# A change to a kernel

A Trainium2 kernel in Tile. Each change is traced through the code before it is run; then its result is given, and at the end why.

## The inputs

From the reference program:

~~~python
D_MODEL = 1024
BATCH = 1
SEQ = 512
DEPTH = 1
GRID_W = 64
HEAD_DIM = 64
A_HEADS = D_MODEL // (2 * HEAD_DIM)
A_KV_HEADS = A_HEADS // 4
A_WINDOW = 128
A_BLOCK = 128
B_HEADS = D_MODEL // (2 * HEAD_DIM)
B_KH_MAX = 8
B_KW = 16
D_FF = 4 * D_MODEL
EPS = 1e-6
A_WIDTH = A_HEADS * HEAD_DIM
A_KV_WIDTH = A_KV_HEADS * HEAD_DIM
B_WIDTH = B_HEADS * HEAD_DIM
IN_WIDTH = A_WIDTH + 2 * A_KV_WIDTH + 3 * B_WIDTH + 2 * D_MODEL
DEPTH_2 = 2
N_Q_HEADS = 8
N_KV_HEADS = 2
GQA_GROUP = N_Q_HEADS // N_KV_HEADS
ATTN_WIDTH = N_Q_HEADS * HEAD_DIM
KV_WIDTH = N_KV_HEADS * HEAD_DIM
N_CONV_GROUPS = 8
CONV_WIDTH = N_CONV_GROUPS * HEAD_DIM
MIX_WIDTH = ATTN_WIDTH + CONV_WIDTH
CONV_K = 3
WINDOW = 128
BLOCK = 128
D_FF_2 = 2816
NORM_EPS = 1e-6
Q_END = ATTN_WIDTH
K_END = Q_END + KV_WIDTH
V_END = K_END + KV_WIDTH
CB_END = V_END + CONV_WIDTH
CC_END = CB_END + CONV_WIDTH
CH_END = CC_END + CONV_WIDTH
IN_WIDTH_2 = CH_END
_drawn_inputs = setup_inputs
def setup_inputs(seed=0):
    out = dict(first_inputs(seed))
    for name, value in second_inputs(seed + 1).items():
        if name != "x":
            out[name + "_2"] = value
    return out
def setup_inputs(seed=0):
    import zlib
    import numpy as np
    out = dict(_drawn_inputs(seed))
    spreads = {}
    factors = {'norm_mix': 5.75,
     'b_gate': 21.407,
     'sink': 8.0,
     'rpb': 4.143,
     'attn_sink_2': 3.43,
     'norm_mlp': 6.297}
    for name, (base, spread) in spreads.items():
        noise = np.random.default_rng([zlib.crc32(name.encode()), seed]).standard_normal(out[name].shape)
        drawn = base * np.exp(spread * noise) if base else spread * noise
        out[name] = __import__('jax').numpy.asarray(drawn.astype(out[name].dtype))
    for name, factor in factors.items():
        out[name] = (out[name] * factor).astype(out[name].dtype)
    return out
~~~

## The kernel

This version passes the check below. Parts that the changes do not touch are left out, as marked.

~~~python
from contextlib import ExitStack
import numpy as np
import concourse.bass as bass
import concourse.tile as tile
from concourse import mybir
from concourse._compat import with_exitstack
F32 = mybir.dt.float32
F32R = mybir.dt.float32r
AF = mybir.ActivationFunctionType
ALU = mybir.AluOpType
PSUM = bass.MemoryType.PSUM
P = 128
S = 512
H = S // 2
D = 1024
KC = D // P
# ... lines 17 to 19 left out
QS = HD ** -0.5
UNIT = 1024
RAW_BUFS = 5
# ... lines 23 to 28 stand in the diff
VEC = {v: i for i, v in enumerate(VEC_NAMES)}
V_BG = 8 * len(VEC_NAMES)
V_CV = V_BG + 16
V_N = V_CV + 24
PRODUCTS = (1, 2, 6, 7, 5, 4, 3)
# ... lines 34 to 47 left out
    return [list(range(e - n, e)) for e, n in zip(ends, sizes)]
SLICES1 = cut([4, 4, 6, 6, 6, 6])
SLICES2 = cut([4, 6, 6, 6])
# ... lines 51 to 60 stand in the diff
        places, done = 3 * len(ps), 0
        for i, p in enumerate(ps):
            for j, group in enumerate(((1, 2), (6, 7), (5, 4))):
                steps += [("P", p, k) for k in group]
                upto = len(atoms) * (3 * i + j + 1) // places
                steps += atoms[done:upto]
                done = upto
            steps.append(("P", p, 3))
    s = len(slices) - 1
    steps += [("D", s, 0, 0), ("D", s, 1, 0)]
    for n in range(KC):
        steps += [("D", s, n, 1)] + ([("D", s, n + 2, 0)] if n + 2 < KC else [])
    return steps
def pairs1(ms):
    return [ms[i] for i in range(0, len(ms), 2)]
def pairs2(ms):
# ... lines 77 to 82 left out
def weight_plan():
    rows = np.arange(D)
# ... lines 85 to 87 left out
    def tile_(key, arr, layer, r, c, parts=(0, 1)):
        blocks[key] = (arr, layer, r, [c])
        items.extend((key, p) for p in parts)
    for key in MIX1_HEAD + FILL_AB + GB_ORDER:
# ... lines 92 to 94 left out
        elif kind == "qa":
# ... lines 96 to 102 left out
        for step in ffn_order(slices, pairs):
# ... lines 104 to 112 left out
    for l in range(2):
        for f in ("ffn1", "ffn2"):
# ... lines 115 to 122 left out
            for n in range(KC):
                tile_((l, "wo", n), "w_out_2", l, np.concatenate([attn_rows, 512 + half]), _block(0, n))
    units, where = [], {}
    for key, _ in items:
        if key in where:
            continue
        arr, layer, r, cols = blocks[key]
        if arr is None:
            where[key] = [(len(units), 0), (len(units) + 1, 0)]
            units += [[(name, layer, r, c)] for name, c in cols]
        else:
            w = len(r)
            last = units[-1] if units else None
            if last and not pair_unit(last, blocks) and sum(len(b[2]) for b in last) + w <= UNIT:
                where[key] = [(len(units) - 1, sum(len(b[2]) for b in last))]
                last.append((arr, layer, r, cols[0]))
            else:
                where[key] = [(len(units), 0)]
                units.append([(arr, layer, r, cols[0])])
# ... lines 142 to 150 left out
def mask_b():
    out = np.zeros((P, 2, 48), np.float32)
    for v, i in enumerate((0, 3)):
# ... lines 154 to 158 left out
    return out.reshape(P, 2 * 48)
@with_exitstack
def two_blocks(ctx, tc, plan, xT, wstream, vecs, sinks, rpb_g, dists, masks, outT):
    nc = tc.nc
    items, blocks, units, where = plan
    cst = ctx.enter_context(tc.tile_pool(name="cst", bufs=1))
    raw_p = ctx.enter_context(tc.tile_pool(name="raw", bufs=RAW_BUFS))
    wt_p = ctx.enter_context(tc.tile_pool(name="wt", bufs=RING))
    ft_p = ctx.enter_context(tc.tile_pool(name="ft", bufs=5))
    at_p = ctx.enter_context(tc.tile_pool(name="at", bufs=3))
    sm_p = ctx.enter_context(tc.tile_pool(name="sm", bufs=3))
    acc_p = ctx.enter_context(tc.tile_pool(name="acc", bufs=3, space=PSUM))
    y_p = ctx.enter_context(tc.tile_pool(name="yp", bufs=1, space=PSUM))
    sp_p = ctx.enter_context(tc.tile_pool(name="sp", bufs=2, space=PSUM))
    ctx.enter_context(tc.manual_schedule())
    xt = cst.tile([P, KC, S], F32, name="xt")
    x = [xt[:, n, :] for n in range(KC)]
    slot = [cst.tile([P, S], F32R, name=f"r{n}") for n in range(50)]
    pth = cst.tile([P, 768], F32R, name="pth")
    ptl = cst.tile([P, 768], F32R, name="ptl")
    slot += [pth[:, :S], ptl[:, :S]]
    inv = cst.tile([P, S], F32, name="inv")
    inv2 = cst.tile([P, S], F32, name="inv2")
    vec = cst.tile([P, V_N], F32, name="vec")
    ident = cst.tile([P, P], F32, name="ident")
    ones = cst.tile([P, P], F32, name="ones")
    onec = cst.tile([P, 1], F32, name="onec")
    dummy = cst.tile([P, 1], F32, name="dummy")
    epst = cst.tile([P, 1], F32, name="epst")
    dst = cst.tile([P, 640], F32, name="dst")
    msk = cst.tile([P, 2, 48, 1], F32, name="msk")
    snk = cst.tile([P, 3, 8], F32, name="snk")
    nsnk = cst.tile([P, 3, 8], F32, name="nsnk")
    hbg = cst.tile([P, 16], F32, name="hbg")
    gfg = cst.tile([P, KC], F32, name="gfg")
    sqa = inv
    free = list(range(16, 52))
    def take(n, late=False):
        ids = [i for i in free if i >= 28] if late else list(free)
        got = ids[:n]
        assert len(got) == n, "no free slot"
        for i in got:
            free.remove(i)
        return got
    def give(ids):
        free.extend(ids)
        free.sort()
    def pair_of(ids):
        return slot[ids[0]], slot[ids[1]]
    xh = [slot[2 * n] for n in range(KC)]
    xl = [slot[2 * n + 1] for n in range(KC)]
    xop = list(zip(xh, xl))
    xs = []
    for i in range(4):
        s = slot[7 * i:7 * i + 7]
        lo, hi = slice(0, H), slice(H, S)
        xs.append({"b11": (s[0][:, lo], s[1][:, lo]), "t1": (s[0][:, hi], s[1][:, hi]),
# ... lines 216 to 218 left out
    st = {"unit": 0, "split": 0, "next": 0, "off": 0}
    raw, ready, live, sums_of, uses, combined = {}, {}, set(), {}, {}, set()
    for key, _ in items:
        for u, _ in where[key]:
            uses[u] = uses.get(u, 0) + 1
    def load_unit():
        u = st["unit"]
        if u >= len(units):
            return
        st["unit"] += 1
        w = sum(len(b[2]) for b in units[u])
        r = raw_p.tile([P, UNIT], F32, tag="raw", name=f"raw{u}")
        src = wstream[st["off"]: st["off"] + P * w].rearrange("(p f) -> p f", p=P)
        st["off"] += P * w
        nc.sync.dma_start(r[:, :w], src)
        raw[u] = r
    def parts_of(key, part):
        nk = len(blocks[key][2]) // P
        h = nk // 2
        return (0, h) if part == 0 else (h, nk)
    def combine(idx):
        if idx >= len(items) or idx in combined:
            return
        combined.add(idx)
        key, part = items[idx]
        if key[1:2] == ("P",) and part in (6, 7, 3):
            ra, rb = raw[where[key][0][0]], raw[where[key][1][0]]
            a11, a12, a21, a22 = ra[:, :S], ra[:, S:], rb[:, :S], rb[:, S:]
# ... lines 247 to 252 left out
    def split_item(idx):
        key, part = items[idx]
# ... lines 255 to 275 left out
        for u, _ in where[key]:
            uses[u] -= 1
            if uses[u] == 0:
                raw.pop(u)
                freed.append(u)
        while freed and min(freed) == st["oldest"]:
            freed.remove(st["oldest"])
            st["oldest"] += 1
            load_unit()
    freed = []
    st["oldest"] = 0
    def split_to(idx):
        oldest = min(live) if live else st["next"]
        idx = min(idx, oldest + RING - 1, len(items) - 1)
        while st["split"] <= idx:
            split_item(st["split"])
            st["split"] += 1
    def item(key, part, ahead=None):
        idx = st["next"]
        assert items[idx] == (key, part), (items[idx], (key, part))
        live.add(idx)
        split_to(idx + (AHEAD if ahead is None else ahead))
        st["next"] += 1
        return idx
    def done(idx):
        live.discard(idx)
        ready.pop(idx)
    class hid_of:
        def __init__(self, hid, ms):
            self.hid, self.ms = hid, ms
        def __len__(self):
            return len(self.ms)
        def __getitem__(self, k):
            return pair_of(self.hid[self.ms[k]])
    class Tile:
        def __init__(self, key, opnd, pool=None):
# ... lines 312 to 318 stand in the diff
            for kc in order:
                part = 0 if kc < parts_of(self.key, 0)[1] else 1
                for p in range(part + 1):
                    if p not in self.got:
                        self.fetch(p)
                h, lo = ready[self.got[part]]
                k0, k1 = parts_of(self.key, part)
                c = slice((kc - k0) * P, (kc - k0) * P + P)
                hx, lx = self.opnd[kc]
                self.n += 1
                end = self.n == len(self.opnd)
                nc.tensor.matmul(self.ps, h[:, c], hx, start=(self.n == 1), stop=False)
                nc.tensor.matmul(self.ps, h[:, c], lx, start=False, stop=False)
                nc.tensor.matmul(self.ps, lo[:, c], hx, start=False, stop=end)
                self.left[part] -= 1
                if self.left[part] == 0:
                    done(self.got[part])
        def mm_part(self, part):
            k0, k1 = parts_of(self.key, part)
            self.mm(range(k0, k1))
    deferred, evacs, spaced = [], [], []
    def flush():
        todo, deferred[:] = deferred[:], []
        for f in todo:
            f()
    def evacuate():
# ... lines 345 to 354 stand in the diff
        def one():
            held["t"] = Tile(key, opnd)
            held["t"].mm_part(0)
        def two():
            held["t"].mm_part(1)
            flush()
            evacuate()
            evacs.append(lambda: evac(held["t"].ps))
        return [one, two]
    def linear2(keys, opnd, evs, order, late, after=None):
        n_e = len(order) - late
        t0 = Tile(keys[0], opnd)
        t0.mm(order[:n_e])
        t1 = Tile(keys[1], opnd)
        t1.mm(order[:n_e])
        if n_e:
            t0.mm(order[n_e:])
            t1.mm(order[n_e:])
        else:
            for t in (t0, t1):
                t.fetch(0)
                t.fetch(1)
            for kc in order:
                t0.mm([kc])
                t1.mm([kc])
        if after:
            second = after()
            t2 = Tile(keys[2], opnd)
            t2.mm(order[:3])
            second()
            evs[0](t0.ps)
            evs[1](t1.ps)
            t2.mm(order[3:])
            evs[2](t2.ps)
        else:
            evs[0](t0.ps)
            evs[1](t1.ps)
    def ft(name):
        return ft_p.tile([P, S], F32, tag="ft", name=name)
    def big(tag, name):
        return at_p.tile([P, 768], F32, tag=tag, name=name)
    def split_act(src, hi, lo):
        nc.scalar.copy(hi, src)
        nc.vector.tensor_tensor(lo, src, hi.bitcast(F32), ALU.subtract)
    def bank(name, wide=False):
        t = sp_p.tile([P, 1024], F32, tag="sp", name=name)
        return t if wide else t[:, :512]
# ... lines 402 to 420 stand in the diff
        add = squares(n, sqa, "a", adder=adder)
        nc.scalar.activation(xh[n], x[n], AF.Copy, scale=g)
# ... lines 423 to 429 stand in the diff
        g = gcols[:, n:n + 1]
        d = xs[n % 4]
# ... lines 432 to 438 stand in the diff
            u = ft(f"b11_{n}")
            nc.scalar.activation(u[:, lo], x[n][:, lo], AF.Copy, scale=g)
            nc.vector.scalar_tensor_tensor(t[:, lo], x[n][:, hi], g, u[:, lo], ALU.mult, ALU.subtract)
            nc.scalar.copy(s[0][:, lo], u[:, lo])
            nc.scalar.activation(t[:, hi], x[n][:, hi], AF.Copy, scale=g)
            nc.vector.tensor_tensor(s[1][:, lo], u[:, lo], s[0][:, lo].bitcast(F32), ALU.subtract)
            nc.scalar.copy(s[0][:, hi], t[:, lo])
            add = square()
            nc.vector.tensor_tensor(s[1][:, hi], t[:, lo], s[0][:, hi].bitcast(F32), ALU.subtract)
        else:
            t = ft(f"t23_{n}")
            u = ft(f"t4_{n}")
            nc.scalar.activation(s[2], x[n], AF.Copy, scale=g)
            nc.vector.scalar_tensor_tensor(t.rearrange("p (a q) -> p a q", a=2), x[n][:, None, hi].to_broadcast([P, 2, H]), g,
                                           xg.pop(n - 4).rearrange("p (a q) -> p a q", a=2), ALU.mult, ALU.subtract)
# ... lines 454 to 457 left out
            nc.vector.tensor_tensor(s[5], t, s[4].bitcast(F32), ALU.subtract)
            add = square()
            nc.vector.tensor_tensor(s[6][:, hi], u[:, lo], s[6][:, lo].bitcast(F32), ALU.subtract)
# ... lines 461 to 468 stand in the diff
            for i in range(4):
# ... lines 470 to 475 stand in the diff
        nc.vector.tensor_tensor(dg.rearrange("p (i t) -> p i t", i=4), ident[:, None, :].to_broadcast([P, 4, P]),
                                v4[:, :, None].to_broadcast([P, 4, P]), ALU.mult)
        return dg
    def spread(dg, sp):
        nc.tensor.matmul(sp, ones, dg, start=True, stop=True)
        return sp
    def make_inv(new_bank=bank, copy=True):
        vp = var_of(new_bank("varp"), "a")
        v4 = sm_p.tile([P, 4], F32, tag="v4", name="v4")
        nc.scalar.activation(v4, vp[:, 0:4], AF.Sqrt, bias=epst)
        nc.vector.reciprocal(v4, v4)
        dg = diagonal(v4)
        def second():
            sp = spread(dg, new_bank("spread"))
            if copy:
                nc.scalar.copy(inv, sp)
            return sp
        return second
    def preload(func):
        nc.scalar.activation(dummy, epst, func)
    def vcols(key):
        o = 8 * VEC[key]
        return vec[:, o:o + 8]
    def make_attention(kind, q, k, v, y, bias_of, sink_idx, band):
        def keys(i):
            return [i + b for b in band if 0 <= i + b < 4]
        state = {}
        def qk(s):
            c, i = divmod(s, 4)
            ks = keys(i)
            n = P * len(ks)
            sp = bank(f"s{kind}{s}", True).rearrange("p (g k) -> p g k", g=2)
# ... lines 508 to 510 left out
            for g in range(2):
                r = slice(HD * g, HD * g + HD)
                qs = slice(P * i, P * i + P)
                for j, (a, b) in enumerate(((qh, kh), (qh, kl), (ql, kh))):
                    nc.tensor.matmul(sp[:, g, :n], a[r, qs], b[r, sl], start=(j == 0), stop=(j == 2))
# ... lines 516 to 518 left out
            for g in range(2):
                nc.vector.tensor_tensor_reduce(
                    out=t[:, g, :n], in0=sp[:, g, :n], in1=bt[:, g, :n], scale=1.0, scalar=-3.0e38,
                    op0=ALU.add, op1=ALU.max, accum_out=mx[:, g:g + 1])
            nm = mx[:, 2:4]
            if sink_idx is None:
                nc.vector.tensor_scalar(nm, mx[:, 0:2], -1.0, None, ALU.mult)
            else:
# ... lines 527 to 529 left out
                nc.vector.tensor_tensor(mx[:, 4:6], nm, sv, ALU.add)
            state[s] = (t, mx, n, ks)
        def soft(s):
            t, mx, n, ks = state[s]
            if sink_idx is not None:
# ... lines 535 to 539 left out
            def rest():
                if sink_idx is not None:
                    nc.vector.tensor_tensor(den[:, 0:2], den[:, 0:2], mx[:, 6:8], ALU.add)
                nc.vector.reciprocal(den[:, 2:4], den[:, 0:2])
                for g in range(2):
                    nc.vector.tensor_scalar(t[:, g, :n], t[:, g, :n], den[:, 2 + g:3 + g], None, ALU.mult)
            return rest
        def tr(s):
            t, mx, n, ks = state[s]
            pp = bank(f"pt{kind}{s}", True)
            pv = pp.rearrange("p (j g q) -> p j g q", g=2, q=P)
            for j in range(len(ks)):
                for g in range(2):
                    nc.tensor.transpose(pv[:, j, g, :], t[:, g, P * j:P * j + P], ident)
            w = 256 * len(ks)
            split_act(pp[:, :w], pth[:, :w], ptl[:, :w])
            state[s] = ks
        def pv_(s):
            c, i = divmod(s, 4)
            ks = state.pop(s)
            if i == 0:
                evacuate()
                flush()
            vh, vl = v(c)
            if i % 2 == 0:
                state["y"] = bank_y(f"y{kind}{s}").rearrange("p (a g q) -> p a g q", a=2, g=2)
            yp = state["y"]
            last = len(ks) - 1
            for jj, j in enumerate(ks):
                blk = slice(P * j, P * j + P)
                pc = slice(256 * jj, 256 * jj + 256)
                out = yp[:, i % 2, :, :].rearrange("p g q -> p (g q)")
                nc.tensor.matmul(out, vh[:, blk], pth[:, pc], start=(jj == 0), stop=False)
                nc.tensor.matmul(out, vh[:, blk], ptl[:, pc], start=False, stop=False)
                nc.tensor.matmul(out, vl[:, blk], pth[:, pc], start=False, stop=(jj == last))
            if i % 2 == 1:
                y(c, i // 2, yp)
        return qk, soft, tr, pv_
    def run_attention(steps, fillers, needs, head=1):
        n = len(steps)
        slots = n + TR_LAG + 1
        hold = [50, 51]
        assert all(i in free for i in hold)
        free[:] = [i for i in free if i not in hold]
        total = sum(f[1] for f in fillers)
        parts, have, cost = [], set(), [0.0]
        queue = list(fillers)
        def fill():
            if not parts:
                key, c, make = queue.pop(0)
                fs = make()
                parts.extend((key if i == len(fs) - 1 else None, c / len(fs), f) for i, f in enumerate(fs))
            key, c, f = parts.pop(0)
            cost[0] += c
            f()
            have.add(key)
        def fill_to(share, slack):
            while (queue or parts) and cost[0] < total * share - slack:
                fill()
        for _ in range(2 * head):
            fill()
        total -= cost[0]
        cost[0] = 0.0
        for s in range(slots):
            if s < n:
                while not set(needs(s)) <= have:
                    fill()
                if needs(s):
                    evacuate()
                steps[s][0](steps[s][4])
            evacuate()
            if s > TR_LAG:
                k = s - TR_LAG - 1
                steps[k][3](steps[k][4])
            fill_to((s + 0.5) / slots, 0.45)
            if TR_LAG <= s < n + TR_LAG:
                steps[s - TR_LAG][2](steps[s - TR_LAG][4])
            if s < n:
                rest = steps[s][1](steps[s][4])
                split_to(st["next"] + 2)
                rest()
            fill_to((s + 1) / slots, 0.05)
        assert not queue and not parts
        evacuate()
        flush()
        give(hold)
    def scaled(ps, name, scale=1.0):
        t = ft(name)
        if scale == 1.0:
            nc.vector.tensor_tensor(t, ps, inv, ALU.mult)
        else:
            nc.vector.scalar_tensor_tensor(t, ps, scale, inv, ALU.mult, ALU.mult)
        return t
    def scaled_by_columns(ps, name, scale=1.0):
        t = ft(name)
        nc.vector.scalar_tensor_tensor(
            t.rearrange("p (c r) -> p r c", r=8), ps.rearrange("p (r c) -> p r c", r=8), scale,
            inv.rearrange("p (r c) -> p r c", r=8), ALU.mult, ALU.mult)
        return t
    def ev_split(ids, scale=1.0, turn=scaled):
        def f(ps):
            split_act(turn(ps, "evs", scale), slot[ids[0]], slot[ids[1]])
        return f
    def ev_v(ids, turn=scaled):
        def f(ps):
            t = turn(ps, "evv")
            def to_tokens():
                vp = bank("vtr")
                for j in range(4):
                    nc.tensor.transpose(vp[:, P * j:P * j + P], t[:, P * j:P * j + P], ident)
                split_act(vp, slot[ids[0]], slot[ids[1]])
            deferred.append(to_tokens)
        return f
    def y_plain(ids, frees, when_done=None):
        def f(c, ip, yp):
            if c not in ids:
                ids[c] = take(2, late=True)
            hi, lo = pair_of(ids[c])
            cs = slice(256 * ip, 256 * ip + 256)
            for g in range(2):
                r = slice(HD * g, HD * g + HD)
                src = yp[r, :, g, :]
                nc.scalar.copy(hi[r, cs].rearrange("p (a q) -> p a q", a=2), src)
                nc.vector.tensor_tensor(lo[r, cs].rearrange("p (a q) -> p a q", a=2), src,
                                        hi[r, cs].rearrange("p (a q) -> p a q", a=2).bitcast(F32), ALU.subtract)
            if ip == 1:
                give(frees(c))
                if c == 3 and when_done is not None:
                    when_done.append(True)
        return f
    def ev_res(n, scale, prepare):
        def f(ps):
            nc.vector.scalar_tensor_tensor(x[n], ps, scale, x[n], ALU.mult, ALU.add)
            if prepare:
                prepare(n)
        return f
# ... lines 676 to 683 left out
    for _ in range(RAW_BUFS - 2):
# ... lines 685 to 698 left out
    ar = list(range(KC))
# ... lines 700 to 710 left out
        def f(ps):
            nc.scalar.activation(mg[n], scaled(ps, "evg"), AF.Tanh, scale=0.5, bias=hbg[:, n:n + 1])
        return f
    def ev_pa(n):
        def f(ps):
            nc.vector.scalar_tensor_tensor(mg[n], mg[n], 1.0, ps, ALU.add, ALU.mult)
# ... lines 717 to 719 left out
        def f(ps):
            gbt[n] = t = scaled(ps, f"gb{n}")
            nc.scalar.activation(t, t, AF.Tanh, scale=0.5, bias=hbg[:, 8 + n:9 + n])
        return f
    def fill(key):
        def make():
# ... lines 726 to 732 left out
            ids = take(2)
# ... lines 734 to 740 left out
        def f(c, i):
            if (kind, c) not in bias_cache:
                bt = big("bias", f"al{kind}{c}").rearrange("p (g k) -> p g k", g=2)
                for g in range(2):
                    nc.vector.tensor_scalar(bt[:, g, :w], dst[:, d0:d0 + w], -(2.0 ** -(c + 4 * g + 1)), None, ALU.mult)
                bias_cache[(kind, c)] = bt
            bt = bias_cache[(kind, c)]
            return bt[:, :, P:] if i == 0 else bt
# ... lines 749 to 755 left out
    def rpb_bias(c, i):
# ... lines 757 to 761 left out
        if v != 1:
            for g in range(2):
                w = bt[:, g, lo:hi].rearrange("p (c r) -> p c r", r=8)
                nc.vector.tensor_tensor(w, w, msk[:, v // 2, lo // 8:hi // 8, :].to_broadcast([P, (hi - lo) // 8, 8]), ALU.add)
# ... lines 766 to 770 left out
    f_a = make_attention("a", ids_pair(qa), lambda c: pair_of(ka), lambda c: pair_of(va),
# ... lines 772 to 782 left out
    ybop = [pair_of(yb[k]) for k in range(4)]
    give([i for c in range(4) for i in ya[c]])
    mo = [take(2, late=True) for _ in range(KC)]
    def ev_pb(n):
        def f(ps):
            t = gbt.pop(n)
            nc.vector.scalar_tensor_tensor(
                t.rearrange("p (r c) -> p r c", r=8), t.rearrange("p (r c) -> p r c", r=8), 1.0,
                ps.rearrange("p (c r) -> p r c", r=8), ALU.add, ALU.mult)
            nc.vector.tensor_tensor(t, mg[n], t, ALU.add)
            nc.gpsimd.dma_start(x[n], xv[:, n, :])
            split_act(t, slot[mo[n][0]], slot[mo[n][1]])
        return f
    for key in GB_ORDER:
        if key[0] == "gb":
            linear(key, xop, ev_gb(key[1]))
# ... lines 799 to 816 stand in the diff
            key = (name, "P", m)
            if p == 1:
                held[m] = {"X": acc_p.tile([P, S], F32, tag="acc", name=f"X{m}"), "g": ft(f"g{m}"), "u": ft(f"u{m}")}
            d = held[m]
            if p in (2, 7):
                d["YZ"] = bank(f"YZ{m}")[:, :H]
# ... lines 823 to 825 left out
            for k in range(4):
                hx, lx = xs[k][A_OF[p]]
                c = slice(P * k, P * k + P)
                first = k == 0 and p in (1, 2, 7)
                skip = p not in (1, 2, 7)
                nc.tensor.matmul(out, h[:, c], hx, start=first, stop=False, skip_group_check=skip)
# ... lines 832 to 837 left out
            elif p == 2:
                nc.vector.tensor_tensor(g[:, lo], out, g[:, lo], ALU.add)
            elif p == 6:
                nc.scalar.copy(u[:, lo], out)
            elif p == 7:
                nc.scalar.copy(u[:, hi], out)
            elif p == 5:
                nc.scalar.copy(g[:, hi], out)
                nc.vector.tensor_tensor(u[:, hi], u[:, hi], g[:, hi], ALU.add)
            elif p == 4:
                nc.vector.tensor_tensor(u[:, lo], out, u[:, lo], ALU.add)
            else:
                later.extend(finish(m, g, u, out, hid))
                held.pop(m)
# ... lines 852 to 859 stand in the diff
                s = xs[k]["slots"][2 * (j // 2):]
                c = slice(P * k, P * k + P)
                first, skip = j < 2 and k == 0, j >= 2
                nc.tensor.matmul(ps, h[:, c], s[0], start=first, stop=False, skip_group_check=skip)
                nc.tensor.matmul(ps, h[:, c], s[1], start=False, stop=False, skip_group_check=skip)
                nc.tensor.matmul(ps, l[:, c], s[0], start=False, stop=(k == 3), skip_group_check=skip)
            done(idx)
# ... lines 867 to 915 stand in the diff
        nc.vector.scalar_tensor_tensor(g[:, lo], g[:, lo], 0.0, inv[:, lo], ALU.max, ALU.mult)
        nc.vector.scalar_tensor_tensor(u, u, 0.0, inv, ALU.max, ALU.mult)
        nc.scalar.activation(g, g, AF.Square)
        nc.scalar.activation(u, u, AF.Square)
        def split(k, t):
            hid[k] = take(2, late=True)
            split_act(t, *pair_of(hid[k]))
        return [lambda: split(m, g), lambda: split(m + 1, u)]
    def finish_silu(m, g, u, c12, hid):
        lo, hi = slice(0, H), slice(H, S)
        nc.vector.tensor_tensor(g[:, hi], c12, inv[:, hi], ALU.mult)
        nc.vector.tensor_tensor(g[:, lo], g[:, lo], inv[:, lo], ALU.mult)
        nc.vector.tensor_tensor(u, u, inv, ALU.mult)
        def split():
            hid[m] = take(2, late=True)
# ... lines 931 to 938 stand in the diff
        f4 = sm_p.tile([P, 4], F32, tag="f4", name="f4")
        nc.vector.tensor_scalar(v4, vp[:, 4:8], EPS, EPS, ALU.add, ALU.mult)
        nc.vector.tensor_tensor(v4, v4, vp[:, 0:4], ALU.add)
# ... lines 942 to 945 left out
        def second():
            nc.scalar.copy(inv, spread(dg, bank_y("spread")))
            nc.vector.reciprocal(f4, f4)
            dg2 = diagonal(f4)
            def residual():
                invf = big("bias", "invf")[:, :S]
                nc.scalar.copy(invf, spread(dg2, bank_y("invf")))
                def times(n):
                    return lambda: nc.vector.scalar_tensor_tensor(x[n], x[n], gf[:, n:n + 1], invf, ALU.mult, ALU.mult)
# ... lines 955 to 961 stand in the diff
        cs = [take(2, late=True) for _ in range(4)]
        nc.vector.tensor_tensor(inv2, inv, inv, ALU.mult)
        def tap(j, c):
            o = V_CV + 12 * l + 4 * j + c
            return vec[:, o:o + 1]
        def ev_conv(kind, c):
            def f(ps):
                if kind == "cc":
                    tmp["cc"] = u = ft("cc")
                    nc.vector.tensor_tensor(u, ps, inv2, ALU.mult)
                elif kind == "ch":
                    u = tmp["cc"]
                    nc.vector.tensor_tensor(u, u, ps, ALU.mult)
                    tmp["y"] = yv = ft("cy")
                    nc.scalar.activation(yv, u, AF.Copy, scale=tap(2, c))
                    nc.vector.scalar_tensor_tensor(yv[:, 1:], u[:, :S - 1], tap(1, c), yv[:, 1:], ALU.mult, ALU.add)
                    nc.vector.scalar_tensor_tensor(yv[:, 2:], u[:, :S - 2], tap(0, c), yv[:, 2:], ALU.mult, ALU.add)
                else:
                    b = scaled(ps, "cb")
                    nc.vector.tensor_tensor(b, b, tmp["y"], ALU.mult)
                    split_act(b, *pair_of(cs[c]))
            return f
        def fl(key):
            def make():
                if key[0] == "q":
                    qs[key[1]] = take(2)
                    return halves((l,) + key, xop, ev_split(qs[key[1]], QS))
                return halves((l,) + key, xop, ev_conv(*key))
            return (key, 1.0, make)
        f_c = make_attention(f"c{l}", ids_pair(qs), lambda c: pair_of(ks), lambda c: pair_of(vs),
                             y_plain(ys, lambda c: qs[c] + (ks + vs if c == 3 else [])),
                             alibi(f"c{l}", 384, 256), 1 + l, (-1, 0))
        run_attention([(*f_c, s) for s in range(16)], [fl(k) for k in FILL_C],
# ... lines 995 to 1010 stand in the diff
        (nc.sync if n % 2 else nc.scalar).dma_start(outT[P * n:P * n + P, :], x[n])
    assert st["next"] == len(items)
def kernel(**inputs):
# ... lines 1014 to 1031 left out
    for (name, layer), i in VEC.items():
        v = inp[name] if layer is None else inp[name][layer]
# ... lines 1034 to 1059 left out
~~~

## The check

Each version is built for the chip and then run in the instruction-level simulator with its race detector on. The run must end, and the outputs must be finite and agree with the reference within bounds. A version can fail by a data race, a semaphore race, a deadlock, NaN or inf, wrong values, a read of memory that it has not written, or a refusal by the build. The simulator fills memory that was never written with NaN and refuses most reads of bytes that still belong to an earlier tile. Tile gives a tile its slot at its first write; tiles of one tag take their slots in the order in which the code first writes them, while other ready work may be reordered; a deadlock over slots is found when the kernel is built.

## Change 1, to the kernel above

~~~diff
--- before.py
+++ after.py
@@ -23,6 +23,8 @@
 RING = 7
 AHEAD = 5
 TR_LAG = 2
+NORM = (8, 10)
+PLAIN = 2
 VEC_NAMES = [("norm_mix", 0), ("norm_mlp", 0), ("norm_final", None),
              ("ffn1_norm_2", 0), ("ffn1_norm_2", 1), ("mix_norm_2", 0), ("mix_norm_2", 1),
              ("ffn2_norm_2", 0), ("ffn2_norm_2", 1), ("final_norm_2", None)]
@@ -51,10 +53,11 @@
 def ffn_order(slices, pairs):
     steps = []
     first = pairs(slices[0])
-    a, b = first[0], first[1]
-    steps += [("R", a, 0), ("R", a, 1), ("R", a, 2), ("norm", 0), ("R", a, 3), ("P", b, 1), ("norm", 1)]
-    steps += [("P", b, k) for k in PRODUCTS[1:]]
-    steps += [("P", p, k) for p in first[2:] for k in PRODUCTS]
+    plain = min(PLAIN, len(first) - 1)
+    todo = [("R", p, j) for p in first[:plain] for j in range(4)]
+    todo += [("P", p, k) for p in first[plain:] for k in PRODUCTS]
+    for i, step in enumerate(todo):
+        steps += [("norm", h) for h in range(2) if NORM[h] == i] + [step]
     for s in range(1, len(slices)):
         ps = pairs(slices[s])
         atoms = [("D", s - 1, n, part) for n in range(KC) for part in range(2)]
@@ -312,7 +315,8 @@
             self.key, self.opnd, self.n, self.got = key, opnd, 0, {}
             self.left = [b - a for a, b in (parts_of(key, 0), parts_of(key, 1))]
             pool, tag = pool or (acc_p, "acc")
-            self.ps = pool.tile([P, S], F32, tag=tag, name="_".join(str(k) for k in key).replace("(", "").replace(")", ""))
+            name = "_".join(str(k) for k in key).replace("(", "").replace(")", "")
+            self.ps = bank(name) if tag == "sp" else pool.tile([P, S], F32, tag=tag, name=name)
         def fetch(self, part):
             self.got[part] = item(self.key, part)
         def mm(self, order):
@@ -345,10 +349,12 @@
         todo, evacs[:] = evacs[:], []
         for f in todo:
             f()
-    def linear(key, opnd, evac):
-        t = Tile(key, opnd)
+    def linear(key, opnd, evac, pool=None, before=None):
+        t = Tile(key, opnd, pool)
         t.mm(range(len(opnd)))
         flush()
+        if before:
+            before()
         evac(t.ps)
     def halves(key, opnd, evac):
         held = {}
@@ -402,19 +408,28 @@
     def bank_y(name):
         return y_p.tile([P, 512], F32, tag="y", name=name)
     sums, xg = {}, {}
-    def squares(n, acc, key, scale=None, adder=None, apart=False, out=None):
-        sq = acc if n == 0 else ft(f"sq{key}{n}")
+    sq_slots, late_sums = [], []
+    def square_slot():
+        sq_slots.extend(take(1, late=True))
+        return slot[sq_slots[-1]].bitcast(F32)
+    def squares(n, acc, key, scale=None, adder=None, apart=KC, alone=False):
+        own = n >= apart
+        sq = square_slot() if own else acc if n == 0 else ft(f"sq{key}{n}")
         if scale is None:
             nc.scalar.activation(sq, x[n], AF.Square)
         else:
             nc.scalar.activation(sq, x[n], AF.Square, scale=scale)
+        def total():
+            sums[key] = [acc]
+            if n:
+                (adder or nc.vector).tensor_tensor(acc, acc, sq, ALU.add)
         def add():
-            if n == KC - 1 and apart:
-                sums[key] = (acc, sq)
-                return
-            sums[key] = (acc if out is None else out,)
-            if n:
-                (adder or nc.vector).tensor_tensor(sums[key][0], acc, sq, ALU.add)
+            if own and alone:
+                sums[key].append(sq)
+            elif own:
+                late_sums.append(total)
+            else:
+                total()
         return add
     def prep(n, gcols, adder=None):
         g = gcols[:, n:n + 1]
@@ -423,7 +438,7 @@
         nc.vector.scalar_tensor_tensor(xl[n], x[n], g, xh[n].bitcast(F32), ALU.mult, ALU.subtract)
         add()
     def prep_last(n, gcols):
-        add = squares(n, sqa, "a", apart=True)
+        add = squares(n, sqa, "a", apart=7, alone=True)
         nc.scalar.activation(x[n], x[n], AF.Copy, scale=gcols[:, n:n + 1])
         add()
     def prep_pairs(n, gcols, second=None):
@@ -432,7 +447,7 @@
         s = d["slots"]
         lo, hi = slice(0, H), slice(H, S)
         def square():
-            return squares(n, sqa, "a", None if second is None else second[:, n:n + 1])
+            return squares(n, sqa, "a", None if second is None else second[:, n:n + 1], apart=4)
         if n < 4:
             t = big("bias", f"xg{n}")[:, :S] if n < 3 else inv2
             xg[n] = t
@@ -461,8 +476,8 @@
         add()
         if second is not None:
             if n == 0:
-                sums["fp"] = bank_y("sqf")
-            squares(n, sums["fp"], "f", out=ft("sqf") if n == KC - 1 else None)()
+                xg["f"] = square_slot()
+            squares(n, xg["f"], "f", apart=4)()
     def var_of(vp, *keys):
         for m, key in enumerate(keys):
             two = sums.pop(key)
@@ -470,6 +485,9 @@
                 for j, acc in enumerate(two):
                     nc.tensor.matmul(vp[:, 4 * m + i:4 * m + i + 1], acc[:, P * i:P * i + P], onec,
                                      start=(j == 0), stop=(j == len(two) - 1))
+        assert not late_sums
+        give(sq_slots)
+        sq_slots.clear()
         return vp
     def diagonal(v4):
         dg = ft("dg")
@@ -799,18 +817,16 @@
         else:
             linear(key, ybop, ev_pb(key[1]))
     give([i for c in range(4) for i in yb[c]])
-    def out_linear(prefix, op, order, scale, prepare):
+    LAST_POOL = {KC - 2: (y_p, "y"), KC - 1: (sp_p, "sp")}
+    def out_linear(prefix, op, order, scale, prepare, before):
         keys = [prefix + ("wo", n) for n in range(KC)]
         linear2(keys[:2], op, [ev_res(0, scale, prepare), ev_res(1, scale, prepare)], order, 1)
         for n in range(2, KC):
-            linear(keys[n], op, ev_res(n, scale, prepare))
+            linear(keys[n], op, ev_res(n, scale, prepare), LAST_POOL.get(n), before if n == KC - 1 else None)
         preload(AF.Sqrt)
-    out_linear((), [pair_of(i) for i in mo], ar, 0.5, lambda n: prep_pairs(n, vcols(("norm_mlp", 0))))
-    for i in mo:
-        give(i)
     A_OF = {1: "b11", 2: "b21", 6: "t2", 7: "t3", 5: "t1", 4: "t4", 3: "b22"}
     def feed_forward(name, slices, pairs, start, finish, scale, prepare):
-        held, tiles, hid = {}, {}, {}
+        held, tiles, hid = {"plain": []}, {}, {}
         norm, later = {}, []
         lo, hi = slice(0, H), slice(H, S)
         def product(m, p):
@@ -852,8 +868,13 @@
         def plain(m, j):
             key = (name, "R", m)
             if j == 0:
-                held[m] = [(acc_p.tile([P, S], F32, tag="acc", name=f"R{m}_{i}"), ft(f"r{m}_{i}")) for i in range(2)]
-            ps, t = held[m][j % 2]
+                held[m] = []
+                for i in range(2):
+                    ids = take(1, late=True)
+                    ps = bank(f"R{m}_{i}") if held["plain"] else acc_p.tile([P, S], F32, tag="acc", name=f"R{m}_{i}")
+                    held[m].append((ps, slot[ids[0]].bitcast(F32), ids))
+                held["plain"].append(m)
+            ps, t, _ = held[m][j % 2]
             idx = item(key, j, 0)
             h, l = ready[idx]
             for k in range(4):
@@ -867,49 +888,60 @@
             if j < 2:
                 nc.scalar.copy(t[:, hi], ps[:, lo])
         def plain_end(m):
-            (p0, t0), (p1, t1) = held.pop(m)
+            (p0, t0, i0), (p1, t1, i1) = held.pop(m)
             for ps, t in ((p0, t0), (p1, t1)):
                 nc.vector.tensor_tensor(t[:, hi], ps[:, hi], t[:, hi], ALU.add)
                 nc.scalar.copy(t[:, lo], ps[:, lo])
             later.extend(finish(m, t0, t1, t0[:, hi], hid))
-        def down(s, n, part):
+            later.append(lambda: give(i0 + i1))
+        def down(s, n, part, before):
             assert not spaced
             last = s == len(slices) - 1
-            while part == 1 and not set(slices[s]) <= set(hid):
+            while not set(slices[s] if part else slices[s][:len(slices[s]) // 2]) <= set(hid):
                 later.pop(0)()
             if part == 0:
-                tiles[n] = Tile((name, "D", s, n), hid_of(hid, slices[s]), None if last or n % 2 else (y_p, "y"))
+                pool = (LAST_POOL.get(n) if before else None) if last else None if n % 2 else (y_p, "y")
+                tiles[n] = Tile((name, "D", s, n), hid_of(hid, slices[s]), pool)
             tiles[n].mm_part(part)
             if part == 1:
                 if last and n == 0:
                     preload(AF.Sqrt)
+                if last and n == KC - 1 and before:
+                    before()
                 ev_res(n, scale, prepare if last else None)(tiles.pop(n).ps)
                 if n == KC - 1:
                     for m in slices[s]:
                         give(hid.pop(m))
-        for step in ffn_order(slices, pairs):
-            if step[0] == "P":
-                todo = later[:1]
-                del later[:1]
-                product(*step[1:])
-                for f in todo:
-                    f()
-                split_to(st["next"] - 1 + AHEAD)
-                flush()
-                if spaced:
-                    spaced.pop(0)()
-            elif step[0] == "R":
-                plain(*step[1:])
-                split_to(st["next"] - 1 + AHEAD)
-            elif step[0] == "D":
-                down(*step[1:])
-                if later:
-                    later.pop(0)()
-            elif step[1] == 0:
-                norm["second"] = start()
-            else:
-                norm["second"]()
-                plain_end(pairs(slices[0])[0])
+        def first():
+            plain(pairs(slices[0])[0], 0)
+        def rest(before=None):
+            for step in ffn_order(slices, pairs)[1:]:
+                if step[0] == "P":
+                    todo = later[:1]
+                    del later[:1]
+                    product(*step[1:])
+                    for f in todo:
+                        f()
+                    split_to(st["next"] - 1 + AHEAD)
+                    flush()
+                    if spaced:
+                        spaced.pop(0)()
+                elif step[0] == "R":
+                    plain(*step[1:])
+                    for _ in range(-(-len(late_sums) // (4 - step[2]))) if len(late_sums) else ():
+                        late_sums.pop(0)()
+                    split_to(st["next"] - 1 + AHEAD)
+                elif step[0] == "D":
+                    down(*step[1:], before)
+                    if later:
+                        later.pop(0)()
+                elif step[1] == 0:
+                    norm["second"] = start()
+                else:
+                    norm["second"]()
+                    for m in held["plain"]:
+                        plain_end(m)
+        return first, rest
     def finish_relu(m, g, u, c12, hid):
         lo, hi = slice(0, H), slice(H, S)
         nc.vector.scalar_tensor_tensor(g[:, hi], c12, 0.0, inv[:, hi], ALU.max, ALU.mult)
@@ -931,8 +963,6 @@
             split_act(u, *pair_of(hid[m]))
         return [lambda: nc.scalar.activation(g, g, AF.Silu), lambda: nc.vector.tensor_tensor(u, u, g, ALU.mult), split]
     gf = vcols(("norm_final", None))
-    feed_forward("mlp", SLICES1, pairs1, lambda: make_inv(bank_y), finish_relu, 1.0,
-                 lambda n: prep_pairs(n, gfg, gf))
     def boundary_inv():
         vp = var_of(bank_y("varp"), "a", "f")
         v4 = sm_p.tile([P, 4], F32, tag="v4", name="v4")
@@ -955,7 +985,7 @@
                 spaced.extend(times(n) for n in range(KC))
             deferred.append(residual)
         return second
-    def mix2(l):
+    def mix2(l, before):
         qs, ys, tmp = {0: take(2)}, {}, {}
         ks, vs = take(2), take(2)
         linear2([(l,) + k for k in MIX2_HEAD], xop, [ev_split(qs[0], QS), ev_split(ks), ev_v(vs)], ar, 1, make_inv)
@@ -995,16 +1025,26 @@
                       lambda s: [("q", s // 4)] if s >= 4 else [])
         both = [ys[c] for c in range(4)] + cs
         out_linear((l,), [pair_of(i) for i in both], [4, 5, 6, 7, 0, 1, 2, 3], 1.0,
-                   lambda n: prep_pairs(n, vcols(("ffn2_norm_2", l))))
+                   lambda n: prep_pairs(n, vcols(("ffn2_norm_2", l))), before)
         for i in both:
             give(i)
+    mlp = feed_forward("mlp", SLICES1, pairs1, lambda: make_inv(bank_y), finish_relu, 1.0,
+                       lambda n: prep_pairs(n, gfg, gf))
+    out_linear((), [pair_of(i) for i in mo], ar, 0.5, lambda n: prep_pairs(n, vcols(("norm_mlp", 0))), mlp[0])
+    for i in mo:
+        give(i)
+    rest = mlp[1]
     for l in range(2):
-        feed_forward((l, "ffn1"), SLICES2, pairs2, (lambda: make_inv(bank_y)) if l else boundary_inv, finish_silu, 0.5,
-                     lambda n: prep(n, vcols(("mix_norm_2", l))))
-        mix2(l)
-        feed_forward((l, "ffn2"), SLICES2, pairs2, lambda: make_inv(bank_y), finish_silu, 0.5,
-                     (lambda n: prep_last(n, vcols(("final_norm_2", None)))) if l else
-                     (lambda n: prep_pairs(n, vcols(("ffn1_norm_2", 1)))))
+        ffn1 = feed_forward((l, "ffn1"), SLICES2, pairs2, (lambda: make_inv(bank_y)) if l else boundary_inv, finish_silu,
+                            0.5, lambda n: prep(n, vcols(("mix_norm_2", l))))
+        ffn2 = feed_forward((l, "ffn2"), SLICES2, pairs2, lambda: make_inv(bank_y), finish_silu, 0.5,
+                            (lambda n: prep_last(n, vcols(("final_norm_2", None)))) if l else
+                            (lambda n: prep_pairs(n, vcols(("ffn1_norm_2", 1)))))
+        rest(ffn1[0])
+        ffn1[1]()
+        mix2(l, ffn2[0])
+        rest = ffn2[1]
+    rest()
     last = make_inv(copy=False)()
     for n in range(KC):
         nc.vector.tensor_tensor(x[n], x[n], last, ALU.mult)
~~~

### Trace

1. The hunks, in order.
- `NORM = (8, 10)` and `PLAIN = 2` are new constants.
- `ffn_order`: two plain pairs (8 "R" steps), norm 0 before step 8, norm 1 before step 10.
- `Tile`: tag "sp" takes `bank(name)` from `sp_p` (2 slots).
- `linear`: takes `pool`, and runs `before()` between the matmuls and `evac`.
- `squares`: for n >= `apart` the square goes to `slot[..].bitcast(F32)`, and the add waits in `late_sums`.
- `prep_last`: `apart=7, alone=True`.
- `prep_pairs`: `apart=4`; the "f" sum moves from PSUM to a slot.
- `var_of`: gives `sq_slots` back.
- `out_linear`: tile 6 on "y", tile 7 on "sp"; `before` at n = 7.
- `plain`, `plain_end`: staging in slots; the second pair on "sp".
- `down`: `before`, pools, a new `hid` wait for part 0.
- Driver: `first` and `rest`; each feed-forward's ("R", a, 0) runs inside the previous stage.

2. Does the weight stream keep its order? For SLICES1, slice 0 is [0,1,2,3], `first` = [0,2], `plain = min(2, 1)` = 1. `todo` has 4 R + 7 P = 11 steps, so indices 8 and 10 both exist. Norm 0 comes after products 1,2,6,7 and norm 1 before product 3. For SLICES2 the body of `pairs2` is left out; with four pairs `todo` has 8 + 14 steps. `first()` fetches ("R", a, 0) after the matmuls of tile 7 have fetched both its parts, and `rest` skips it by `[1:]`. `assert items[idx] == (key, part)` therefore meets the same sequence.

3. Does `first()` read operands that tile 7 has not yet prepared? `plain(a, 0)` reads `xs[k]["slots"][2 * (j // 2):]`, so s[0] and s[1] at j = 0, k = 0..3. `prep_pairs` writes s[0] and s[1] in its `n < 4` branch. `before()` runs at n = 7, after `ev_res` for 0..6. s[2] is read from j = 2 on, after `prep_pairs(7)`. The order closes it.

4. Are the `late_sums` drained before `var_of`? With one sum there are 4 entries (n = 4..7). After R steps j = 1, 2, 3 the pops are ceil(4/3) = 2, ceil(2/2) = 1, ceil(1/1) = 1. At the mlp boundary there are 8 entries: 3, then ceil(5/2) = 3, then 2. Both reach zero, and `assert not late_sums` holds. `sqa = inv` is first rewritten at n = 0 and `inv` proper only in `norm["second"]`, after `var_of`. `finish` at product 3 reads `inv` after norm 1 in both orders. In `prep_last`, n = 0..6 set `sums["a"] = [acc]` and n = 7 appends, giving two accumulated matmuls.

5. Are there enough late slots? `take(late=True)` draws from 28..51, 24 slots.
- First `out_linear`: `mo` holds 16, squares 4 (n = 4..7), plain 2: 22.
- mlp last `down`: `hid` 12, `xg["f"]` 1, squares 8, plain 2: 23. The n = 7 squares are taken before `give(hid.pop(m))`, so 23 is the peak.
- `mix2`: `ys` 8 + `cs` 8 + 4 + 2 = 22.
- ffn1 after the boundary: 9 squares + 4 plain = 13.

Each count is at most 24. Other holders may sit in left-out lines.

6. PSUM slots, first trip. In `out_linear`, tiles 0..5 cycle the 3 "acc" slots, tile 6 takes "y", tile 7 takes "sp". `R_0` and `R_1` take "acc"; only `R_0` is written before `evac` of tile 7, and every earlier "acc" tile is evacuated.
- mlp: X takes the third "acc" slot. YZ (p = 2) and YZ (p = 7) use the two "sp" slots. `varp` and `spread` follow tile 6 on "y".
- ffn (two plain pairs): pair 2 holds both "sp" slots until `plain_end` at norm 1.
- Does a YZ need "sp" earlier? Step 8 is product 1 (X on "acc"), and step 9 is product 2, with `d["YZ"] = bank(...)`. Norm 1 stands before step 10.

7. That last point followed through. With `plain` = 2, `R{b}_0` and `R{b}_1` occupy both "sp" slots from steps 4 and 5. Step 9 writes a third "sp" tile. A slot frees only after `plain_end(b)` reads it, on VectorE and ScalarE. These reads are coded after step 9, behind `norm["second"]()`, whose `spread` matmul is coded after the YZ matmuls. The adds and copies in `plain_end` do not read `inv`, but after product 2 comes `nc.vector.tensor_tensor(g[:, lo], out, g[:, lo], ALU.add)`, which needs YZ and precedes the `plain_end` adds on VectorE in code order. The Trainium skill, "PSUM — Partial Sum Buffer", states that the VectorE queue is strict FIFO.

8. Is step 9 really product 2 with both slots held? `PRODUCTS = (1, 2, 6, 7, 5, 4, 3)`, and `todo[8]` = (P,1), `todo[9]` = (P,2). The loop emits norm h before `todo[i]` with `NORM[h] == i`, so the order is norm 0, P1, P2, norm 1, P6. This holds if `pairs2(slices[0])` has at least three entries. The first printed lines of `finish_silu` show one hidden block per pair (`hid[m]` only), so four blocks give four pairs, while `finish_relu` covers m and m + 1. The cycle in code order is: YZ write needs an "sp" slot, the slot needs `plain_end`'s vector add, and that add is queued behind the add that reads YZ. Ready work may be reordered in general, but the kernel enters `tc.manual_schedule()`. If the `plain_end` adds could move ahead, the cycle would open: they depend only on R matmuls and `t`. The ScalarE copy in `plain_end` is coded behind `nc.scalar.copy(inv, spread(...))`, which needs a matmul coded after YZ. Both readers therefore sit behind the stalled tile in code order.

9. Remaining places.
- New operands: `slot[..].bitcast(F32)` is written by ScalarE and VectorE as float32, and `var_of` reads it as a float32 matmul operand against `onec`. The same F32R tiles serve as float32r matmul operands elsewhere. Each such use follows a fresh `split_act` write.
- `t[:, hi]` is written at j < 2 before `plain_end` reads it, and `t[:, lo]` is written in `plain_end` before `finish`.
- `give(i0 + i1)` follows the splits in `later`. In `down`, the `while` pops `later` until the half slice is in `hid`.
- "ft": product holds g, u, and `diagonal` one more, 3 of 5.
- No SBUF or PSUM tile grows.

10. Weighing. Stream order, slot counts, sums and operand order close. The "sp" tag does not: in the first SLICES2 feed-forward, (0, "ffn1"), three tiles want two slots, and the releasing reads are coded after the third tile's write and its reader. The mlp stage, with one plain pair, escapes this. The forecast is a slot deadlock found when the kernel is built, unless the schedule lifts `plain_end` ahead of product 2.

Verdict before the run: it deadlocks (chance of passing: 14 in 100).

### Result

The version deadlocked.

~~~text
DeadlockException: Deadlock detected!
Tile YZ2_7531 (needed by I-7532, InstMatmult from kernel.py::847) is waiting for a slot of tag 'sp' of pool 'sp' (bufs=2); all of that tag's slots are held by R1_0_7417, R1_1_7418.
Tile raw137_7726 (needed by I-7727, InstDMACopy from kernel.py::236) is waiting for a slot of tag 'raw' of pool 'raw' (bufs=5); all of that tag's slots are held by raw132_7287, raw133_7395, raw134_7397, raw135_7549, raw136_7551.
If the tiles on a line above must be live at the same time, raise bufs= for their tag or give some of them another tag.
  line 1096, in kernel: with tile.TileContext(nc) as tc:
~~~

## Trying a fix

Steps 7 and 8 found it: `YZ2_7531` is the third "sp" tile, `R1_0_7417` and `R1_1_7418` hold both slots, and `NORM = (8, 10)` puts their release behind product 2. The `raw137_7726` line is likely the stalled stream behind it. Norm 1 must precede that product.

~~~diff
--- before.py
+++ after.py
@@ -24,5 +24,5 @@
 AHEAD = 5
 TR_LAG = 2
-NORM = (8, 10)
+NORM = (8, 9)
 PLAIN = 2
 VEC_NAMES = [("norm_mix", 0), ("norm_mlp", 0), ("norm_final", None),
~~~

With two plain pairs the order becomes norm 0, product 1, norm 1, product 2, so `plain_end` reads both "sp" tiles before YZ is written. Product 1 needs only the third "acc" slot. With one plain pair, norm 1 moves before product 4, still ahead of `finish` at product 3. The boundary leaves 13 product steps for 8 entries of `spaced`, and "ft" holds at most g, u, `dg` and `dg2`. Later stages, never scheduled before, remain the risk. Chance of passing: 83 in 100.

The patched version was refused by the build.

~~~text
DOES NOT COMPILE: [INTERNAL_ERROR] [NCC_INLA001] Unhandled exception with message: === BIR verification failed ===
Reason: Instruction output is consumed by FP32r matmult I-598 but is not rounded to FP32r
Instruction: I-7351
Opcode: Activation
Instruction Source: (Activation: I-7351)Source Kernel "kernel:"File "kernel.py",line 419
Output index: 0
Argument AP:
Access Pattern: [[768,128],[1,512]]
Offset: 0
Memory Location: {pth_135}@SB<0,135296>(128x3072)#Internal DebugInfo: <pth_135||[128, 768]>
[cut]
~~~

### A second try, on top of the first

The first fault is gone; scheduling now ends and a second fault it hid shows. Activation I-7351, line 419, is the Square in `squares`; it writes 512 float32 columns of `pth`, which FP32r matmul I-598 consumes, likely a probability product. At the mlp boundary the 23rd late slot is 28 + 22 = 50, `pth[:, :S]`. I-598 is numbered earlier, so later rounded writes evidently do not excuse the location. `slot[...].bitcast(F32)` in `square_slot` and `plain` puts unrounded values into F32R tiles; other slots likely fail too. The trace is cut. Rounding would coarsen sums and hidden values, so the repair must supply F32 homes: `ft`, "bias" and `inv2`, with only the n = 7 additions delayed.

~~~diff
--- before.py
+++ after.py
@@ -409,8 +409,7 @@
         return y_p.tile([P, 512], F32, tag="y", name=name)
     sums, xg = {}, {}
-    sq_slots, late_sums = [], []
+    late_sums = []
     def square_slot():
-        sq_slots.extend(take(1, late=True))
-        return slot[sq_slots[-1]].bitcast(F32)
+        return ft("sqs")
     def squares(n, acc, key, scale=None, adder=None, apart=KC, alone=False):
         own = n >= apart
@@ -448,5 +447,5 @@
         lo, hi = slice(0, H), slice(H, S)
         def square():
-            return squares(n, sqa, "a", None if second is None else second[:, n:n + 1], apart=4)
+            return squares(n, sqa, "a", None if second is None else second[:, n:n + 1], apart=7)
         if n < 4:
             t = big("bias", f"xg{n}")[:, :S] if n < 3 else inv2
@@ -478,5 +477,5 @@
             if n == 0:
                 xg["f"] = square_slot()
-            squares(n, xg["f"], "f", apart=4)()
+            squares(n, xg["f"], "f", apart=7)()
     def var_of(vp, *keys):
         for m, key in enumerate(keys):
@@ -487,6 +486,4 @@
                                      start=(j == 0), stop=(j == len(two) - 1))
         assert not late_sums
-        give(sq_slots)
-        sq_slots.clear()
         return vp
     def diagonal(v4):
@@ -871,9 +868,13 @@
                 held[m] = []
                 for i in range(2):
-                    ids = take(1, late=True)
-                    ps = bank(f"R{m}_{i}") if held["plain"] else acc_p.tile([P, S], F32, tag="acc", name=f"R{m}_{i}")
-                    held[m].append((ps, slot[ids[0]].bitcast(F32), ids))
+                    if held["plain"]:
+                        ps = bank(f"R{m}_{i}")
+                        t = ft(f"r{m}_{i}") if i else inv2
+                    else:
+                        ps = acc_p.tile([P, S], F32, tag="acc", name=f"R{m}_{i}")
+                        t = big("bias", f"r{m}_{i}")[:, :S]
+                    held[m].append((ps, t))
                 held["plain"].append(m)
-            ps, t, _ = held[m][j % 2]
+            ps, t = held[m][j % 2]
             idx = item(key, j, 0)
             h, l = ready[idx]
@@ -889,10 +890,9 @@
                 nc.scalar.copy(t[:, hi], ps[:, lo])
         def plain_end(m):
-            (p0, t0, i0), (p1, t1, i1) = held.pop(m)
+            (p0, t0), (p1, t1) = held.pop(m)
             for ps, t in ((p0, t0), (p1, t1)):
                 nc.vector.tensor_tensor(t[:, hi], ps[:, hi], t[:, hi], ALU.add)
                 nc.scalar.copy(t[:, lo], ps[:, lo])
             later.extend(finish(m, t0, t1, t0[:, hi], hid))
-            later.append(lambda: give(i0 + i1))
         def down(s, n, part, before):
             assert not spaced
~~~

No printed float32 write to an F32R slot remains. The first plain pair takes two of three "bias" slots, leaving one for `invf`; the second takes `inv2`, free after `prep_pairs(7)`, and one "ft" tile. "ft" peaks at five: the f sum, t, u and two squares. Two late sums drain in R steps 1 and 2. That full pool is the main risk; left-out users of it or of "bias" could still deadlock. Chance of passing: 80 in 100.

The patched version passed the check.

The run confirms that norm 1 before product 2 frees the "sp" tiles in time and that float32 homes satisfy the rounding rule; the patched version was not run on a chip. It cures both faults and keeps two plain pairs and early R steps. It gives up the slot-backed squares and staging, and the delayed adds for n = 4 to 6. "Two late sums" holds at the mlp boundary; elsewhere in `prep_pairs` there is one.

## Why change 1 failed

A tile waits for a slot while every slot of its tag is held, as the build's message states; so the reads that free one have to be able to run before the waiting write. Before the change the one plain pair stood on "acc", which left both "sp" slots to the YZ tiles.

The second rule is the verifier's: an output that an FP32r matmul consumes has to be rounded to FP32r. Before the change the squares and the staging lay in "ft" tiles, in `inv` or, for the first "f" square and its running sum, in the PSUM tile `bank_y("sqf")`, all declared `F32`.

On a chip. The build stops while the instructions are being ordered, so no program exists and nothing reaches a chip.

The trace in hindsight. Step 9 is false where it accepts the float32 views because "Each such use follows a fresh `split_act` write": the build refused such a view after the first repair, a fault that the deadlock had hidden. Its count of "3 of 5" leaves out `dg2`, a second `diagonal` at the boundary.

Step 8 says that moving the `plain_end` adds ahead would open the cycle, yet `nc.scalar.copy(t[:, lo], ps[:, lo])` reads the same PSUM tile and would have to move as well.

Steps 7 and 8 decided the deadlock and hold in that. The names in the message confirm at least three pairs, which step 8 had inferred, and the build did not lift `plain_end` ahead of product 2. The slot counts of step 5 recount as 22, 23, 22 and 13, but rest partly on left-out lines; the patched version no longer draws these squares and staging tiles from the slots.

To carry over. When a change makes tiles of a pool tag live longer or moves them to another tag, list the steps by index and count that tag's live tiles at each new first write against `bufs`. Check that the reads which free a slot do not have to wait, through data or through queue order, for the write that needs it. When scratch data moves into a tile that FP32r matmuls read, check that the instructions that compute it into that tile round it, at whatever point of the code they stand.
